# A change to a kernel

A Trainium2 kernel in raw Bass. Each change is traced through the code before it is run; then its result is given, and at the end why.

## The inputs

From the reference program:

~~~python
D_MODEL = 1024
BATCH = 1
SEQ = 512
DEPTH = 1
D_MIX = D_MODEL
HEAD_SIZE = 64
RWKV_DIM = D_MIX // 2
RWKV_HEADS = RWKV_DIM // HEAD_SIZE
POOL_DIM = D_MIX - RWKV_DIM
POOL_WINDOWS = (2, 4, 8, 16)
POOL_GROUPS = len(POOL_WINDOWS)
POOL_GROUP_DIM = POOL_DIM // POOL_GROUPS
DECAY_LORA = max(32, int(round(1.8 * D_MODEL ** 0.5 / 32)) * 32)
AAA_LORA = max(32, int(round(1.8 * D_MODEL ** 0.5 / 32)) * 32)
GATE_LORA = max(32, int(round(0.6 * D_MODEL ** 0.8 / 32)) * 32)
N_DIR = 2
RWKV_IN = 3 * RWKV_DIM + N_DIR * DECAY_LORA + N_DIR * AAA_LORA + GATE_LORA
D_IN = RWKV_IN + POOL_DIM
RWKV_SPLITS = (RWKV_DIM, 2 * RWKV_DIM, 3 * RWKV_DIM,
               3 * RWKV_DIM + N_DIR * DECAY_LORA,
               3 * RWKV_DIM + N_DIR * DECAY_LORA + N_DIR * AAA_LORA)
GN_EPS = 64e-5
RMS_EPS = 1e-5
N_KEYS = 128
N_EXPERTS = N_KEYS * N_KEYS
PEER_HEADS = 8
PEER_TOPK = 16
PEER_QDIM = 256
PEER_KHALF = PEER_QDIM // 2
PEER_BLOCK = 128
DEPTH_2 = 2
CHUNK = 64
def setup_inputs(seed=0):
    out = dict(first_inputs(seed))
    for name, value in second_inputs(seed + 1).items():
        if name != "x":
            out[name + "_2"] = value
    return out
def setup_inputs(seed=0):
    import zlib
    import numpy as np
    out = dict(_drawn_inputs(seed))
    spreads = {}
    factors = {'mem_norm_2': 8.0,
     'gla_gate_b_2': 3.506,
     'gla_out_norm_2': 13.565,
     'mem_qk_norm_2': 8.0,
     'conv_b_2': 2.848}
    for name, (base, spread) in spreads.items():
        noise = np.random.default_rng([zlib.crc32(name.encode()), seed]).standard_normal(out[name].shape)
        drawn = base * np.exp(spread * noise) if base else spread * noise
        out[name] = __import__('jax').numpy.asarray(drawn.astype(out[name].dtype))
    for name, factor in factors.items():
        out[name] = (out[name] * factor).astype(out[name].dtype)
    return out
~~~

## The kernel

This version passes the check below. Parts that the changes do not touch are left out, as marked.

~~~python
from contextlib import ExitStack
from itertools import islice
import concourse.bass as bass
from concourse import mybir
F32 = mybir.dt.float32
BF16 = mybir.dt.bfloat16
F16 = mybir.dt.float16
GATE_SCALE = 2.0 ** 15
U32 = mybir.dt.uint32
I32 = mybir.dt.int32
ALU = mybir.AluOpType
ACT = mybir.ActivationFunctionType
AX = mybir.AxisListType.X
P = 128
ALIGN = 256
S = 512
ST = S // P
D = 1024
DT = D // P
HEAD = 64
RW = 512
RT = RW // P
# ... lines 23 to 26 left out
T_R, T_K, T_V, T_WD, T_AD, T_GD, T_POOL = 0, 4, 8, 12, 13, 14, 16
# ... lines 28 to 62 left out
    def __init__(self):
        self.taken, self.apart, self.stale = [], [], []
    def semaphore(self, nc, name):
        self.taken.append(nc.alloc_semaphore(name=name))
        return self.taken[-1]
# ... lines 68 to 76 left out
    stream.order, stream.slots = order, 6
# ... lines 78 to 85 left out
def col(c, name, at=0, n=1, parts=P):
    first = COLUMN_AT[name] + at
    return c.cols[0:parts, first:first + n]
class Constants:
    def __init__(self, nc, c, columns):
        self.nc, self.c, self.columns = nc, c, columns
        self.loaded = c.semaphore(nc, "const_loaded")
        self.zeroed = c.semaphore(nc, "const_zeroed")
        self.heads_zeroed = c.semaphore(nc, "const_heads_zeroed")
        self.ones_made = c.semaphore(nc, "const_ones_made")
# ... lines 96 to 136 left out
def three_passes(nc, out, w_high, w_low, x_high, x_low, start, stop):
    nc.tensor.matmul(out, w_high.bitcast(F32R), x_high.bitcast(F32R), start=start, stop=False)
    nc.tensor.matmul(out, w_high.bitcast(F32R), x_low.bitcast(F32R), start=False, stop=False)
    return nc.tensor.matmul(out, w_low.bitcast(F32R), x_high.bitcast(F32R), start=False, stop=stop)
def fill(nc, c, bank, n):
    for _ in range(n):
        nc.tensor.matmul(bank[:, 0:2 * P], c.ident[:, :].bitcast(BF16)[:, 0:P], c.ones[:, :].bitcast(BF16), start=True, stop=True)
class SplitWeights:
    RAW = 4
    def __init__(self, nc, c, ctx, name, w, per_piece, pieces, turn, width=P, raw=None, side=None, split=2, order=None):
# ... lines 147 to 151 left out
        self.raw = ring("raw", self.RAW) if raw is None else raw
        self.high, self.low = ring("high", self.SPLIT), ring("low", self.SPLIT)
        self.loaded = [c.semaphore(nc, f"{name}_loaded{r}") for r in range(self.RAW)]
        self.high_made = c.semaphore(nc, f"{name}_high_made")
        self.low_made = c.semaphore(nc, f"{name}_low_made")
        self.wait_met = c.semaphore(nc, f"{name}_pool_wait_met")
        self.used = c.semaphore(nc, f"{name}_used")
# ... lines 159 to 166 left out
    def make_high(self, dve, i, b):
        dve.wait_ge(self.loaded[b % self.RAW], (i * (self.turn // self.RAW) + b // self.RAW) * 16 + 16)
        dve.wait_ge(self.used, i * self.turn + b + 1)
        take_high(self.nc, self.high[:, b % self.SPLIT, :, :], self.raw[:, b % self.RAW, :, :]).then_inc(self.high_made, 1)
    def begin_low(self, pool):
        pool.sem_inc(self.low_made, self.RAW)
    def make_low(self, pool, i, b):
        pool.wait_ge(self.high_made, i * self.turn + b + 1)
        pool.sem_inc(self.wait_met, 1)
        s, r = b % self.SPLIT, b % self.RAW
        take_low(self.nc, self.low[:, s, :, :], self.raw[:, r, :, :], self.high[:, s, :, :]).then_inc(self.low_made, 1)
# ... lines 178 to 188 left out
    def products(self, pe, i, b, out, x_high, x_low, rows=lambda k: P, ready=None):
# ... lines 190 to 206 left out
class LateNorm:
    def __init__(self, nc, c, name, sq, total, log, inv=None, eps=EPS, refined=False, before=None, bank=None):
        ctx = self.room = ExitStack() if before is None else before.room
        def sb(x, shape):
            return ctx.enter_context(nc.sbuf_tensor(f"{name}_{x}", shape, F32, side="right", align_bytes=ALIGN))
        def sem(x):
            return c.semaphore(nc, f"{name}_{x}")
        self.nc, self.c, self.gain, self.eps, self.refined = nc, c, name, eps, refined
        self.sq, self.total, self.log = sq, total, log
        if before is None:
            self.high, self.low = sb("high", [P, DT, S]), sb("low", [P, DT, S])
# ... lines 218 to 223 left out
        self.inv = sb("inv", [P, S])[:, :] if inv is None else inv
        self.bias_set, self.high_made, self.low_made = sem("bias_set"), sem("high_made"), sem("low_made")
        self.squared, self.added, self.summed, self.rooted = sem("squared"), sem("added"), sem("summed"), sem("rooted")
# ... lines 227 to 239 left out
    def square(self, act, k):
        if k >= 2:
            act.wait_ge(self.added, max(k - 2, 1))
        self.nc.scalar.activation(self.sq[:, k % 2, :], self.c.x[:, k, :], ACT.Square).then_inc(self.squared, 1)
# ... lines 244 to 249 left out
        before = self.total if k >= 2 else self.sq[:, 0, :]
        self.nc.vector.tensor_tensor(self.total, before, self.sq[:, k % 2, :], ALU.add).then_inc(self.added, 1)
    def sum(self, pe):
        pe.wait_ge(self.added, DT - 1)
        self.nc.tensor.matmul(self.ps[:, :], self.c.ones[:, :], self.total, start=True, stop=True).then_inc(self.summed, 1)
    def root(self, act):
        act.wait_ge(self.bias_set, 1)
        act.wait_ge(self.summed, 1)
        self.nc.scalar.activation(self.log, self.ps[:, :], ACT.Ln, scale=1.0 / D, bias=self.bias[:, 0:1]).then_inc(self.rooted, 1)
        act.wait_ge(self.rooted, 1)
        self.nc.scalar.activation(self.inv, self.log, ACT.Exp, scale=-0.5).then_inc(self.rooted, 1)
    def refine(self, dve):
# ... lines 262 to 271 left out
class Stream:
    def __init__(self, nc, c, name, sources, raw):
        self.nc, self.name, self.sources, self.raw = nc, name, sources, raw
# ... lines 275 to 278 left out
        self.loaded = [c.semaphore(nc, f"{name}_loaded{r}") for r in range(len(raw))]
        self.high_made = c.semaphore(nc, f"{name}_high_made")
        self.low_made = c.semaphore(nc, f"{name}_low_made")
        self.wait_met = c.semaphore(nc, f"{name}_pool_wait_met")
        self.used = c.semaphore(nc, f"{name}_used")
        self.early = {}
    def split_into(self, ctx, slots, side=None):
        columns = max(n * w for _, n, w in self.sources)
        self.slots = slots
        self.high, self.low = (ctx.enter_context(self.nc.sbuf_tensor(f"{self.name}_{x}", [P, slots, columns], F32, side=side, align_bytes=ALIGN))
                               for x in ("high", "low"))
# ... lines 290 to 306 left out
    def make_high(self, dve, b):
        dve.wait_ge(self.loaded[b % len(self.raw)], self.landed[b])
        if b >= self.slots:
            dve.wait_ge(self.used, b - self.slots + 1)
        take_high(self.nc, self.high_of(b), self.raw_of(b)).then_inc(self.high_made, 1)
    def make_low(self, pool, b):
        pool.wait_ge(self.high_made, b + 1)
        pool.sem_inc(self.wait_met, 1)
        take_low(self.nc, self.low_of(b), self.raw_of(b), self.high_of(b)).then_inc(self.low_made, 1)
# ... lines 316 to 336 left out
def packed_parts(n):
    parts, at = [], n * P
# ... lines 339 to 353 left out
def residual_split(nc, c, name, stream, k_tiles, parts, high, low, begun=0, whole=None, rows=lambda k: P, late=None, following=None, ahead=0, store=None, shared=False):
# ... lines 355 to 360 left out
        ps = [ctx.enter_context(nc.psum_tensor(f"{name}_ps{s}", [P, S], F32)) for s in range(banks)]
# ... lines 362 to 473 left out
    return SplitWeights(nc, c, ctx, name, w, DT, 1, UP_SLOTS, raw=room, side="right")
UP_SLOTS = 4
class DownPieces:
    PARTS = 3
    def __init__(self, nc, weights, w):
# ... lines 479 to 494 left out
    def make_high(self, dve, j):
        b, up = self.first + j, self.up
        dve.wait_ge(up.loaded[b % up.RAW], b // up.RAW * 16 + 16)
        dve.wait_ge(up.used, b + 1)
        take_high(self.nc, self.place(up.high, j), self.place(up.raw, j)).then_inc(up.high_made, 1)
    def make_low(self, pool, j):
        b, up = self.first + j, self.up
        pool.wait_ge(up.high_made, b + 1)
        pool.sem_inc(up.wait_met, 1)
        take_low(self.nc, self.place(up.low, j), self.place(up.raw, j), self.place(up.high, j)).then_inc(up.low_made, 1)
def feed_forward(nc, c, name, weights, down, late, conv, ff_high, ff_low, after=None, following=None, ahead=0, store=None):
    slots = UP_SLOTS
# ... lines 507 to 510 left out
    with ExitStack() as ctx:
# ... lines 512 to 514 left out
        ps = [ctx.enter_context(nc.psum_tensor(f"{name}_ps{s}", [P, S], F32)) for s in range(slots)]
        down_ps = [ctx.enter_context(nc.psum_tensor(f"{name}_down_ps{s}", [P, S], F32)) for s in range(banks)]
        scaled = c.semaphore(nc, f"{name}_scaled")
# ... lines 518 to 662 left out
def tile3(a, i):
    return a[:, bass.ds(i, 1), :].rearrange("p a t -> p (a t)")
def mixer_in(nc, c, columns, x_t, w, p_t, o, room, keep, pool_w, inv_count, tanh_w, ups):
    slots = 4
# ... lines 667 to 670 left out
    late = LateNorm(nc, c, "norm1", c.y[:, 0:2, :], c.y[:, 2, :], c.y[:, 3, :], eps=RMS_EPS, refined=True)
    with late.room, ExitStack() as ctx:
        weights = SplitWeights(nc, c, ctx, "in_w", w, DT, 1, slots, split=4, order=order)
# ... lines 674 to 679 stand in the diff
        sums = room[:, 4 * span:6 * span].rearrange("p (n s) -> p n s", s=span)
        pool_weights = room[:, 6 * span:6 * span + 4 * P].rearrange("p (g n) -> p g n", n=P)
        tile_of = lambda t: o[:, t - T_POOL, :] if t >= T_POOL else p_t[:, t, :]
        pooled, per = c.h[:, 0:4, :], c.h[:, 4:8, :]
        ps = [ctx.enter_context(nc.psum_tensor(f"in_ps{s}", [P, S], F32)) for s in range(slots)]
# ... lines 685 to 687 left out
        scaled = c.semaphore(nc, "in_scaled")
# ... lines 689 to 701 left out
        with nc.Block() as block:
# ... lines 703 to 732 left out
            def _(pool):
                def begin_low(n):
                    pool.wait_ge(begun_high[1], n + 1)
                    pool.sem_inc(weights.wait_met, 1)
                    take_low(nc, part(weights.low, 1, n), part(weights.raw, 1, n), part(weights.high, 1, n)).then_inc(begun_low[1], 1)
# ... lines 738 to 741 left out
                nc.gpsimd.memset(padded[:, :, :], 0.0).then_inc(pool_cleared, 1)
# ... lines 743 to 750 stand in the diff
            @block.tensor
# ... lines 752 to 758 stand in the diff
                        if k % (DT // 2) == 0:
                            pe.wait_ge(begun_low[s], k // (DT // 2) + 1)
                        mm = three_passes(nc, ps[s][:, :], weights.high[:, s, k, :], weights.low[:, s, k, :],
# ... lines 762 to 772 stand in the diff
                            pe.wait_ge(pool_loaded, 32)
# ... lines 774 to 778 left out
                fill(nc, c, pool_ps[0], 24)
            @block.scalar
            def _(act):
# ... lines 782 to 785 left out
                def begin_high(s, n):
                    act.wait_ge(weights.loaded[s] if n else begun_loaded[s], 16)
                    nc.scalar.activation(part(weights.high, s, n).bitcast(F32R), part(weights.raw, s, n), ACT.Copy).then_inc(begun_high[s], 1)
                act.wait_ge(const.loaded, 16)
# ... lines 790 to 795 left out
                part_high(3)
# ... lines 797 to 803 stand in the diff
                for j, tile in enumerate(order):
                    act.wait_ge(scaled, j + 1)
# ... lines 806 to 811 left out
                    if j == order.index(T_WD) + 1:
                        act.wait_ge(shifted, j)
                        nc.scalar.activation(tanh_w, p_t[:, T_WD, :], ACT.Tanh)
# ... lines 815 to 820 left out
            def _(dve):
# ... lines 822 to 848 left out
                def begin_low(n):
                    dve.wait_ge(begun_high[0], n + 1)
                    nc.vector.tensor_tensor(part(weights.low, 0, n).bitcast(F32R), part(weights.raw, 0, n), part(weights.high, 0, n),
                                            ALU.subtract).then_inc(begun_low[0], 1)
                late.begin(dve)
                const.heads(dve)
                dve.wait_ge(const.loaded, 16)
                nc.vector.tensor_tensor(keep[:, :], col(c, "mu0", 0, IN_TILES), col(c, "mu1", 0, IN_TILES),
# ... lines 857 to 862 left out
                late.part_low(dve, 2)
# ... lines 864 to 874 stand in the diff
                    i, s = j // slots, j % slots
                    weights.wait_tile(dve, i, s)
                    nc.vector.tensor_tensor(ps[s][:, :], ps[s][:, :], late.inv, ALU.mult).then_inc(scaled, 1)
                    weights.ahead(weights.make_high, dve, i, s, i == steps - 1)
# ... lines 879 to 882 left out
                    nc.vector.scalar_tensor_tensor(out=out[:, 1:S], in0=ps[s][:, 0:S - 1], scalar=col(c, "mu0", tile),
# ... lines 884 to 890 left out
class Steps:
    def __init__(self, sem, names, start=0):
        self.sem, self.names, self.next, self.start = sem, names, 0, start
    def begin(self, engine):
        engine.sem_inc(self.sem, self.start)
    def ends(self, instruction, name):
        assert self.names[self.next % len(self.names)] == name, (self.names[self.next % len(self.names)], name)
        self.next += 1
        return instruction.then_inc(self.sem, 1)
    def wait(self, engine, turn, name):
        engine.wait_ge(self.sem, turn * len(self.names) + self.names.index(name) + 1 + self.start)
    def wait_before(self, engine, turn):
        engine.wait_ge(self.sem, turn * len(self.names) + self.start)
# ... lines 904 to 910 stand in the diff
            return c.semaphore(nc, f"scan_{name}")
        self.nc, self.c, self.p_t, self.kk, self.lw, self.a, self.kd = nc, c, p_t, kk, lw, a, kd
        self.restart = sb("restart", [P, S])
        self.g, self.gt = p_t[:, T_GD, :], p_t[:, T_WD, :]
        self.ez, self.ek, self.bb = (sb(x, [P, S]) for x in ("ez", "ek", "bb"))
        self.q = [sb("q", [P, S])[:, :], c.y[:, 8, :]]
# ... lines 917 to 922 stand in the diff
        mats = ["Lt0", "Lt1", "L0", "L1", "zk0", "zk1", "qb0", "qb1", "qk0", "qk1"]
# ... lines 924 to 932 left out
        for n in range(ST):
# ... lines 934 to 940 stand in the diff
        self.pool_s = [Steps(sem(f"pool_done{d}"), pool_names) for d in range(2)]
# ... lines 942 to 957 left out
    def decay_pool(self, pool, d, m):
        nc, g, gt, ez, f, mid = self.nc, self.g, self.gt, self.ez, self.f, self.mid
# ... lines 960 to 962 left out
        middle = slice(P // 2, P // 2 + 1)
# ... lines 964 to 970 left out
            done.ends(nc.gpsimd.tensor_tensor(chunks(gt), chunks(g), chunks(g)[:, :, middle].to_broadcast([P, ST, P]), ALU.subtract), "gt")
            done.ends(nc.gpsimd.tensor_copy(mid[:, :], flat(chunks(g)[:, :, middle])), "middle")
# ... lines 973 to 976 left out
            done.ends(nc.gpsimd.tensor_tensor(chunks(gt), centre.to_broadcast([P, ST, P]), chunks(ez[:, :]), ALU.subtract), "gt")
            done.ends(nc.gpsimd.tensor_tensor(mid[:, :], flat(chunks(g)[:, :, P - 1:P]), flat(centre), ALU.subtract), "middle")
        done.wait(pool, m, "middle")
        here, there = (slice(0, ST - 1), slice(1, ST)) if d == 0 else (slice(1, ST), slice(0, ST - 1))
        last = slice(P - 1, P) if d == 0 else slice(0, 1)
        done.ends(nc.gpsimd.tensor_tensor(f[d][:, here], flat(chunks(gt)[:, here, last]), mid[:, there], ALU.add), "f")
        done.ends(nc.gpsimd.tensor_tensor(ez[:, :], gt, decay, ALU.subtract), "gz")
    def prepare_pool(self, pool, d, m):
        nc, q, bb, ek = self.nc, self.q[d], self.bb, self.ek
        act_s, pool_s = self.act_s[d], self.pool_s[d]
        act_s.wait(pool, m, "eq")
        pool.sem_inc(self.met, 1)
# ... lines 989 to 999 stand in the diff
        if at == (2, 0):
            pool_s.wait(act, m, "gt")
            act_s.ends(nc.scalar.activation(self.q[d], gt, ACT.Exp, scale=-EXP_MINUS_HALF), "eq")
        if at == (2, 1):
            act_s.ends(nc.scalar.activation(self.ek[:, :], gt, ACT.Exp, scale=EXP_MINUS_HALF), "ek")
        if at == (3, 0):
# ... lines 1006 to 1011 stand in the diff
        if at == (0, 1):
            if other[1] >= 0:
                self.pool_s[other[0]].wait(dve, other[1], "gz")
# ... lines 1015 to 1020 stand in the diff
    with ExitStack() as ctx:
        def sb(name, shape):
            return ctx.enter_context(nc.sbuf_tensor(f"gates_{name}", shape, F32))
# ... lines 1024 to 1030 stand in the diff
        ps = ctx.enter_context(nc.psum_tensor("gates_ps", [P, 4, S], F32))
        pb = ctx.enter_context(nc.psum_tensor("gates_pb", [P, RT, S], F32))
        squared, length_summed, bounded, rooted = sem("squared"), sem("length_summed"), sem("bounded"), sem("rooted")
# ... lines 1034 to 1042 stand in the diff
            @block.scalar
            def _(act):
# ... lines 1045 to 1056 stand in the diff
                    nc.scalar.activation(a[:, n, :], ps[:, at % 4, :], ACT.Sigmoid, bias=col(c, "a0", n)).then_inc(drained, 1)
                    if at + 1 < RT:
                        square(at + 1)
                    if at % 2:
# ... lines 1061 to 1063 left out
                        nc.scalar.activation(kd[:, m, :], a[:, m, :], ACT.Identity, scale=col(c, "k_a", m), bias=less_k_a[:, m:m + 1]).then_inc(damped, 1)
                for at, n in enumerate(paired, first_decay):
                    act.wait_ge(product, at + 1)
                    nc.scalar.activation(lw[:, n, :], ps[:, at % 4, :], ACT.Sigmoid, bias=col(c, "w0", n)).then_inc(drained, 1)
                    if at == first_decay:
                        for x in range(2):
                            nc.scalar.activation(low[:, x, :], p_t[:, T_GD + x, :], ACT.Sigmoid).then_inc(low_ready, 1)
                nc.scalar.preload_act_table_set("natural_log_exp_and_others")
                root(0)
# ... lines 1073 to 1078 stand in the diff
            @block.gpsimd
            def _(pool):
# ... lines 1081 to 1087 stand in the diff
                def length_of(m):
                    pe.wait_ge(squared, m + 1)
                    nc.tensor.matmul(pb[:, m, :], c.ones64[:, :], sq[:, m, :], start=True, stop=True).then_inc(length_summed, 1)
                def gate_tile(n):
                    pe.wait_ge(drained, n - 3)
                    m = n % RT
                    cols = slice(m * P, (m + 1) * P)
# ... lines 1095 to 1116 left out
                for m in range(RT):
                    pe.wait_ge(bounded, m + 1)
# ... lines 1119 to 1125 stand in the diff
                    m = n % RT
                    if n < RT:
                        dve.wait_ge(damped, m + 1)
                    else:
                        dve.wait_ge(drained, 2 * m + 2)
                        nc.vector.tensor_scalar(kd[:, n, :], a[:, n, :], col(c, "k_a", m), less_k_a[:, m:m + 1], ALU.mult, ALU.add).then_inc(key_damped, 1)
                        dve.wait_ge(key_damped, m + 1)
                    nc.vector.tensor_tensor(kd[:, n, :], kd[:, n, :], p_t[:, T_K + m, :], ALU.mult).then_inc(key_made, 1)
                def pair(m):
                    dve.wait_ge(key_made, 2 * m + 2)
                    nc.vector.tensor_tensor(ksum[:, m, :], kd[:, m, :], kd[:, RT + m, :], ALU.add).then_inc(pair_added, 1)
                    dve.wait_ge(pair_added, m + 1)
# ... lines 1138 to 1152 stand in the diff
                    key(m)
                    pair(m)
                    if m == 1:
                        for n in range(RT):
                            dve.wait_ge(length_summed, n + 1)
                            nc.vector.tensor_scalar(length[:, n, :], pb[:, n, :], 1e-24, None, ALU.max).then_inc(bounded, 1)
                dve.wait_ge(ahead.made, 3)
                dve.wait_ge(drained, first_decay + 1)
# ... lines 1161 to 1172 stand in the diff
    order = [(t, p) for p in range(2) for t in range(banks)] + [(t, p) for t in range(banks, DT) for p in range(2)]
    pieces = len(order)
    prime_at = (pieces - 4, pieces - 2)
    with ExitStack() as ctx:
        def sb(x, shape):
            return ctx.enter_context(nc.sbuf_tensor(f"gn_{x}", shape, F32))
        def sem(x):
            return c.semaphore(nc, f"gn_{x}")
# ... lines 1181 to 1183 left out
        sq, log, inv, step = (sb(x, [P, 2, S]) for x in ("sq", "log", "inv", "step"))
        dev = ctx.enter_context(nc.psum_tensor("gn_dev", [P, 2, S], F32))
        var = ctx.enter_context(nc.psum_tensor("gn_var", [P, 2, S], F32))
        ps = [ctx.enter_context(nc.psum_tensor(f"{name}_ps{s}", [P, S], F32)) for s in range(banks)]
        eps_set, centre_made, centred, squared, spread, rooted = (
            sem(x) for x in ("eps_set", "centre_made", "centred", "squared", "spread", "rooted"))
# ... lines 1190 to 1193 left out
        with nc.Block() as block:
# ... lines 1195 to 1264 left out
            def _(act):
                def square(m):
                    act.wait_ge(centred, m + 1)
                    if m >= 2:
                        act.wait_ge(refined, 3 * (m - 2) + 1)
                    nc.scalar.activation(sq[:, m % 2, :], dev[:, m % 2, :], ACT.Square).then_inc(squared, 1)
                def root(m):
# ... lines 1272 to 1304 left out
            def _(dve):
# ... lines 1306 to 1309 left out
                def refine(m):
# ... lines 1311 to 1369 left out
def mixer_scan(nc, c, ahead, p_t, kk, lw, a, kd, o, back):
    pw = c.h[:, 0:2, :].rearrange("p a (c s) -> p (a c) s", s=P)
    square = c.h[:, 2:4, :].rearrange("p a (c s) -> p (a c) s", s=P)
    units = lambda x: x.rearrange("p a (c s) -> p (a c) s", s=P)
    zk_t = units(p_t[:, T_WD:T_WD + 2, :])
    with ExitStack() as ctx:
        def sb(name, shape):
            return ctx.enter_context(nc.sbuf_tensor(f"scan_{name}", shape, F32))
        def two(name, shape):
            return [sb(f"{name}{d}", shape) for d in range(2)]
        z, kb, bb, q, f, state = ahead.ez, ahead.ek, ahead.bb, ahead.q, ahead.f, ahead.state
# ... lines 1381 to 1390 left out
        ps = [ctx.enter_context(nc.psum_tensor(f"scan_ps{n}", [P, 4, P], F32)) for n in range(8)]
        kinds, s_met = ahead.kinds, ahead.met
        pe_s, dve_s, act_s, pool_s = ahead.pe_s, ahead.dve_s, ahead.act_s, ahead.pool_s
        pair = lambda x: x.rearrange("p c (a d) -> p c a d", a=2)
        chunk_at = lambda d, n: n if d == 0 else ST - 1 - n
        to = [{"zk": zk_t, "qb": qb_t[d], "qk": qk_t[d]} for d in range(2)]
        nothing = lambda at: None
        half = [slice(0, HEAD), slice(HEAD, P)]
# ... lines 1399 to 1405 left out
        with nc.Block() as block:
# ... lines 1407 to 1412 left out
                    pool_s[d].ends(nc.gpsimd.tensor_tensor(inverse_t[:, :, :], square[:, :, HEAD:P], units_, ALU.add), "Tt")
                    dve_s[d].wait(pool, m, "L1")
                    pool.sem_inc(s_met, 1)
                    pool_s[d].ends(nc.gpsimd.tensor_tensor(pw[:, :, 0:HEAD], pw[:, :, 0:HEAD], units_, ALU.subtract), "less")
# ... lines 1417 to 1471 left out
            def _(dve):
# ... lines 1473 to 1486 left out
                def solve(d, m, beside):
# ... lines 1488 to 1496 left out
                    for h in range(2):
# ... lines 1498 to 1503 stand in the diff
                        done.ends(nc.vector.tensor_tensor(mine, pair(c_bank[h][second_half[d], :, :]), mine, ALU.add), f"X{h}")
# ... lines 1505 to 1691 left out
def peer_scores(nc, c, weights, late, keys_t, scores, topk, ahead):
    slots = WQ_SLOTS
    tiles = 2 * HEADS
    first_unit = 2
    with ExitStack() as ctx:
        keys = ctx.enter_context(nc.sbuf_tensor("wq_keys", [P, slots, KEYS], F32))
        q = ctx.enter_context(nc.sbuf_tensor("wq_q", [P, slots, S], F32))
        ps = [ctx.enter_context(nc.psum_tensor(f"wq_ps{s}", [P, S], F32)) for s in range(slots)]
        pk = [ctx.enter_context(nc.psum_tensor(f"wq_scores{s}", [P, ST, KEYS], F32)) for s in range(2)]
        loaded = [c.semaphore(nc, f"wq_keys_loaded{s}") for s in range(slots)]
# ... lines 1702 to 1788 left out
class TopK:
    def __init__(self, nc, c, ctx, scores, idx, gate):
        half = 2 * HEADS
        def sb(name, shape, dt=F32):
            return ctx.enter_context(nc.sbuf_tensor(f"topk_{name}", shape, dt))
# ... lines 1794 to 1797 left out
        self.less = c.y[:, 0:4, :].rearrange("p a (r k) -> p (a r) k", k=KEYS)
# ... lines 1799 to 1872 left out
    def numbers(self, dve, t, pause=lambda: None):
# ... lines 1874 to 1882 left out
        square = lambda x: x[:, :, :].rearrange("p h (a b) -> p h a b", a=TOPK)
# ... lines 1884 to 1926 left out
        def sb(name, shape):
            return ctx.enter_context(nc.sbuf_tensor(f"mem_{name}", shape, F32))
        def sem(name):
            return c.semaphore(nc, f"mem_{name}")
        sq = sb("sq", [P, DT, MEM])
        log = sb("log", [P, MEM])
        inv = sb("inv", [P, MEM])
        inv_t = sb("inv_t", [P, MT])
        eps = sb("eps", [P, 1])
        scaled, scaled_made = ahead.scaled, ahead.scaled_made
        wk = [ahead.key_weights, sb("wk1", [P, 2, DT, P])[:, :, :, :]]
        wv = [sb(f"wv{n}", [P, DT, MEM]) for n in range(2)]
        key_sq, key_log, key_inv = ([sb(f"key_{x}{n}", [P, 2, MEM]) for n in range(2)] for x in ("sq", "log", "inv"))
# ... lines 1940 to 1949 left out
        squared, summed, logged, rooted = sem("squared"), sem("summed"), sem("logged"), sem("rooted")
        root_turned, root_kept = sem("root_turned"), sem("root_kept")
        key_done, key_copied, key_rooted, key_squared, key_summed, key_logged, key_raised, key_normed, key_kept = (
            sem(f"key_{x}") for x in ("done", "copied", "rooted", "squared", "summed", "logged", "raised", "normed", "kept"))
# ... lines 1954 to 2089 left out
        self.scaled = [blocks[:, :, 1:3, :], blocks[:, :, 0:4:3, :]]
        self.loaded = c.semaphore(nc, "mem_loaded")
# ... lines 2092 to 2137 left out
        def sb(name, shape):
            return ctx.enter_context(self.nc.sbuf_tensor(f"expert_{name}", shape, F32, side="right", align_bytes=ALIGN))
# ... lines 2140 to 2174 left out
        def sb(name, shape, dt=F32):
            return ctx.enter_context(nc.sbuf_tensor(f"eu_{name}", shape, dt))
        def sem(name):
            return c.semaphore(nc, f"eu_{name}")
# ... lines 2179 to 2352 left out
                def make_high(i, b):
                    act.wait_ge(used, i * BODY + b + 1)
                    for n in range(2):
                        act.wait_ge(u_turned, i * (2 * BODY) + 2 * b + n + 1 + 4)
                        nc.scalar.activation(high[b % SLOTS][:, 4 * n:4 * n + 4, :].bitcast(F32R), ps_u[n][:, :, :], ACT.Copy).then_inc(high_made, 1)
# ... lines 2358 to 2465 left out
        def sb(name, shape, dt=F32):
            return ctx.enter_context(nc.sbuf_tensor(f"ev_{name}", shape, dt))
        def sem(name):
            return c.semaphore(nc, f"ev_{name}")
# ... lines 2470 to 2582 left out
                def make_low(i, b):
                    dve.wait_ge(high_made, i * per + b + 1)
                    nc.vector.tensor_tensor(low[b % SLOTS][:, :, :].bitcast(F32R), raw[:, b % 4, :, :], high[b % SLOTS][:, :, :], ALU.subtract).then_inc(low_made, 1)
                    dve.wait_ge(w_high_made, i * per + b + 1)
                    nc.vector.tensor_tensor(w_low[b % SLOTS][:, :].bitcast(F32R), weighed[b % 2][:, :], w_high[b % SLOTS][:, :], ALU.subtract).then_inc(w_low_made, 1)
# ... lines 2588 to 2649 left out
        def sb(name, shape):
            return ctx.enter_context(nc.sbuf_tensor(f"da_{name}", shape, F32))
        def sem(name):
            return c.semaphore(nc, f"da_{name}")
# ... lines 2654 to 2811 left out
                def square(h):
                    act.wait_ge(taken, h + 1)
                    nc.scalar.activation(sq[:, :], out[:, :], ACT.Square).then_inc(squared, 1)
                def root(h):
                    act.wait_ge(normed, h + 1)
                    nc.scalar.activation(sq[:, :], po[h % 2][:, :], ACT.Ln, scale=1.0 / P, bias=c.eps[:, 0:1]).then_inc(logged, 1)
                    act.wait_ge(logged, h + 1)
                    nc.scalar.activation(inv[:, :], sq[:, :], ACT.Exp, scale=-0.5).then_inc(rooted, 1)
# ... lines 2820 to 2846 left out
        def sb(x, shape):
            return ctx.enter_context(nc.sbuf_tensor(f"{name}_{x}", shape, F32, align_bytes=ALIGN))
        def sem(x):
            return c.semaphore(nc, f"{name}_{x}")
# ... lines 2851 to 3084 left out
        def sb(name, shape):
            return ctx.enter_context(nc.sbuf_tensor(f"qkv_{name}", shape, F32, side="right", align_bytes=ALIGN))
        def sem(name):
            return c.semaphore(nc, f"qkv_{name}")
# ... lines 3089 to 3348 left out
    def __init__(self, nc, c, sq, inv, gain, banks, total, name):
        self.nc, self.c, self.sq, self.inv, self.gain, self.banks, self.total = nc, c, sq, inv, gain, banks, total
        self.squared, self.normed, self.logged, self.rooted, self.y_made = (
            c.semaphore(nc, f"{name}_{x}") for x in ("squared", "normed", "logged", "rooted", "y_made"))
    def square(self, act, h, a):
        _, rows, _ = out_place(h, a)
        self.nc.scalar.activation(self.sq[rows, a, :], self.banks(h, a)[rows, :], ACT.Square).then_inc(self.squared, 1)
    def sum(self, pe, h):
        for a in range(2):
            _, rows, _ = out_place(h, a)
            mm = self.nc.tensor.matmul(self.total, self.c.ones[rows, :], self.sq[rows, a, :], start=(a == 0), stop=(a == 1))
        mm.then_inc(self.normed, 1)
# ... lines 3361 to 3369 left out
def gla_attention(nc, c, columns, qk, v, r, log_a, output_gates, late, projection, gain, kept_banks):
# ... lines 3371 to 3373 left out
    with ExitStack() as ctx:
        def sb(name, shape, dt=F32):
            return ctx.enter_context(nc.sbuf_tensor(f"gla_{name}", shape, dt))
        def sem(name):
            return c.semaphore(nc, f"gla_{name}")
# ... lines 3379 to 3393 left out
        sq = sb("sq", [P, 2, S])
# ... lines 3395 to 3421 left out
        with nc.Block() as block:
# ... lines 3423 to 3553 left out
            def _(act):
# ... lines 3555 to 3569 left out
                def root(h):
# ... lines 3571 to 3697 left out
def build(nc, a, out):
    with ExitStack() as ctx:
        def sb(name, shape, dt=F32):
            return ctx.enter_context(nc.sbuf_tensor(name, shape, dt))
# ... lines 3702 to 3720 left out
        for layer in range(2):
            with ExitStack() as weights_room:
# ... lines 3723 to 3728 left out
                else:
                    sum_room = weights_room.enter_context(ExitStack())
                    with nc.sbuf_tensor("at1_mem_q", [P, 2, S], F32) as mem_q, nc.sbuf_tensor("at1_r", [P, GH, S], F32) as r, \
                            nc.sbuf_tensor("gla_gain", [P, 4, 2], F32) as gain, ExitStack() as tail_room:
# ... lines 3733 to 3740 left out
                with nc.sbuf_tensor(f"ff_high{layer}", [P, FT, S], F32) as ff_high, nc.sbuf_tensor(f"ff_low{layer}", [P, FT, S], F32) as ff_low:
# ... lines 3742 to 3752 left out
def mixed_onto_residual(nc, c, name, stream, k_tiles, rows=lambda k: P, late=None, following=None, shared=False):
    with ExitStack() as ctx:
        high, low = (ctx.enter_context(nc.sbuf_tensor(f"{name}_y_{x}", [P, k_tiles, S], F32, align_bytes=ALIGN)) for x in ("high", "low"))
        raw = ctx.enter_context(nc.sbuf_tensor(f"{name}_raw", [P, 2, k_tiles // 2 * P], F32))
        stream.raw[2:] = [raw[:, n, :] for n in range(2)]
        residual_split(nc, c, name, stream, k_tiles, 2, high, low, begun=2, whole=c.y, rows=rows, late=late, following=following, shared=shared)
def mixer(nc, c, a):
    with ExitStack() as ctx:
        def sb(name, shape):
            return ctx.enter_context(nc.sbuf_tensor(f"mix_{name}", shape, F32))
# ... lines 3763 to 3766 left out
        p_t = first.enter_context(nc.sbuf_tensor("mix_p", [P, T_POOL, S], F32))
        wu, au, gu, tanh_w = c.y[:, 8, :], c.y[:, 9, :], c.y[:, 0:2, :], c.y[:, 2, :]
        with nc.sbuf_tensor("in_keep", [P, IN_TILES], F32) as keep:
            mixer_in(nc, c, a["columns"], a["x"], a["w_in"], p_t, o, kept.rearrange("p a s -> p (a s)"), keep, a["pool_w"], a["inv_count"], tanh_w, ((au, a["ra_up"]), (wu, a["rw_up"]), (gu, a["rg_up"])))
# ... lines 3771 to 3777 stand in the diff
        retire_semaphores(c)
# ... lines 3779 to 3784 left out
def experts(nc, c, a, late, weights, lasting):
    act_d = nc.dram_tensor("expert_act", [KEYS, P, DENSE], F32).ap()
    g_d = nc.dram_tensor("expert_gates", [DENSE // CHUNK, P, KEYS, CHUNK], F32).ap()
    with ExitStack() as ctx:
        def sb(name, shape, dt=F32):
            return ctx.enter_context(nc.sbuf_tensor(f"expert_{name}", shape, dt))
# ... lines 3791 to 3796 left out
        with nc.sbuf_tensor("norm2_unit_high", [P, DT, S], F32, align_bytes=ALIGN) as c.h_high, \
                nc.sbuf_tensor("norm2_unit_low", [P, DT, S], F32, align_bytes=ALIGN) as c.h_low:
# ... lines 3799 to 3820 left out
class OutputGates(Stream):
    SLOTS = 4
    def __init__(self, nc, c, w):
        half = DT // 2
        sources = [packed_columns(w, p * half, (p + 1) * half, packed_parts(n)) for n in range(PACKED) for p in range(2)]
        super().__init__(nc, c, "glar", sources, [c.h[:, n, :] for n in range(3)] + [c.y[:, 8, :]])
        self.slots = self.SLOTS
# ... lines 3828 to 3835 left out
def project_gla(nc, c, a, stream, begun, late, output_gates, qk, v, spare, mem_q, log_a):
# ... lines 3837 to 3847 left out
    with ExitStack() as ctx:
        def sb(name, shape):
            return ctx.enter_context(nc.sbuf_tensor(f"glav_{name}", shape, F32, side="right", align_bytes=ALIGN))
        def sem(name):
            return c.semaphore(nc, f"glav_{name}")
# ... lines 3853 to 3869 left out
        with nc.Block() as block:
# ... lines 3871 to 3973 left out
            def _(pe):
                def tile(u):
                    kind = kinds[u][0]
                    m, parts = 16 if kind == "gl" else P, len(pieces_of[u])
# ... lines 3978 to 3988 left out
                def values(n):
                    p, kk = n // half, n % half
# ... lines 3991 to 4028 left out
        def sb(name, shape):
            return ctx.enter_context(nc.sbuf_tensor(f"at{layer}_{name}", shape, F32))
# ... lines 4031 to 4058 left out
def layout(np, i):
# ... lines 4060 to 4066 left out
    fill = 2 * P - GATE
# ... lines 4068 to 4151 left out
~~~

## The check

Each version is built for the chip and then run in the instruction-level simulator with its race detector on. The run must end, and the outputs must be finite and agree with the reference within bounds. A version can fail by a data race, a semaphore race, a deadlock, NaN or inf, wrong values, a read of memory that it has not written, or a refusal by the build. The simulator fills memory that was never written with NaN and refuses most reads of bytes that still belong to an earlier tile.

## Change 1, to the kernel above

~~~diff
--- before.py
+++ after.py
@@ -674,6 +674,7 @@
         const = Constants(nc, c, columns)
         begun_loaded = [c.semaphore(nc, f"in_begun_loaded{s}") for s in range(2)]
         begun_high = [c.semaphore(nc, f"in_begun_high_made{s}") for s in range(2)]
+        next_high = c.semaphore(nc, "in_next_high_made")
         begun_low = [c.semaphore(nc, f"in_begun_low_made{s}") for s in range(2)]
         part = lambda x, s, n: x[:, s, n * (DT // 2):(n + 1) * (DT // 2), :]
         padded = room[:, 0:4 * span].rearrange("p (g s) -> p g s", s=span)
@@ -743,8 +744,6 @@
                 for s in range(2):
                     pool.wait_ge(begun_low[s], 2)
                 pool.sem_inc(weights.low_made, 2)
-                for b in range(2, slots):
-                    weights.make_low(pool, 0, b)
                 with pool.Fori(0, steps - 1) as i:
                     for s in range(slots):
                         weights.ahead(weights.make_low, pool, i, s, False)
@@ -752,7 +751,7 @@
             def _(pe):
                 weights.begin_products(pe)
                 pe.wait_ge(const.ones_made, 2)
-                fill(nc, c, ps[2], 12)
+                fill(nc, c, ps[2], 20)
                 for k in range(DT):
                     pe.wait_ge(late.low_made, k + 1)
                     for s in range(2):
@@ -762,11 +761,21 @@
                                           late.high[:, k, :], late.low[:, k, :], start=(k == 0), stop=(k == DT - 1))
                         if k == DT - 1:
                             mm.then_inc(weights.used, 1)
-                late.sum(pe)
+                        if k == s == 0:
+                            fill(nc, c, ps[2], 8)
                 for j in range(2, IN_TILES):
                     if j >= slots:
                         pe.wait_ge(shifted, j - slots + 1)
-                    weights.products(pe, j // slots, j % slots, ps[j % slots][:, :], late.high, late.low)
+                    if j == 2:
+                        pe.wait_ge(weights.low_made, j + 1 + weights.RAW)
+                        for k in range(DT):
+                            mm = three_passes(nc, ps[j][:, :], weights.high[:, j, k, :], weights.low[:, j, k, :],
+                                              late.high[:, k, :], late.low[:, k, :], start=(k == 0), stop=(k == DT - 1))
+                            if k == 5:
+                                late.sum(pe)
+                        mm.then_inc(weights.used, 1)
+                    else:
+                        weights.products(pe, j // slots, j % slots, ps[j % slots][:, :], late.high, late.low)
                     if j in product_behind:
                         g = product_behind[j]
                         if g == 0:
@@ -797,7 +806,12 @@
                 begin_high(1, 1)
                 for k in range(4, DT):
                     part_high(k)
-                for k in range(DT):
+                for b in range(2, slots):
+                    act.wait_ge(weights.loaded[b], 16)
+                    nc.scalar.activation(weights.high[:, b, :, :].bitcast(F32R), weights.raw[:, b, :, :], ACT.Copy).then_inc(next_high, 1)
+                    for k in range((b - 2) * 2, (b - 2) * 2 + 2):
+                        late.square(act, k)
+                for k in range(4, DT):
                     late.square(act, k)
                 late.root(act)
                 act.wait_ge(scale_made, 2)
@@ -864,11 +878,15 @@
                 begin_low(1)
                 for k in range(3, DT):
                     late.part_low(dve, k)
-                dve.sem_inc(weights.high_made, 2)
+                dve.wait_ge(begun_low[1], 2)
                 for k in range(DT):
                     late.add_square(dve, k)
-                    if k in (2, 4):
-                        weights.make_high(dve, 0, k // 2 + 1)
+                    if k in (1, 3):
+                        b = 2 + k // 2
+                        dve.wait_ge(next_high, b - 1)
+                        nc.vector.tensor_tensor(weights.low[:, b, :, :].bitcast(F32R), weights.raw[:, b, :, :], weights.high[:, b, :, :],
+                                                ALU.subtract).then_inc(weights.low_made, 1)
+                dve.sem_inc(weights.high_made, slots)
                 late.refine(dve)
                 steps_of_pool = pool_steps()
                 for j, tile in enumerate(order):
@@ -904,7 +922,7 @@
 LEVELS = 6
 class ScanAhead:
     KINDS = ("Lt", "L", "zk", "qb", "qk")
-    def __init__(self, nc, c, ctx, p_t, kk, lw, a, kd):
+    def __init__(self, nc, c, ctx, p_t, kk, lw, a, kd, roots):
         def sb(name, shape):
             return ctx.enter_context(nc.sbuf_tensor(f"scan_{name}", shape, F32))
         def sem(name):
@@ -917,6 +935,8 @@
         self.mid = sb("mid", [P, ST])
         self.f = [sb(f"f{d}", [P, ST]) for d in range(2)]
         self.state = sb("state", [P, 2, P])
+        self.roots = roots
+        self.scaled = sem("key_scaled")
         self.upper, self.lower, self.unit = (sb(x, [P, HEAD]) for x in ("block_upper", "block_lower", "block_unit"))
         self.filled, self.made, self.met = sem("filled"), sem("constants_made"), sem("pool_wait_met")
         kinds = self.kinds = self.KINDS
@@ -934,7 +954,7 @@
             dve_names += [f"sa{n}"] + ([] if n else ["z_t"]) + ([f"decayed{n}", f"state{n}"] if n < ST - 1 else [])
         tail = ["low0", "low1", "U"] + [x for x in levels if x[0] == "E"] + ["Y0", "Y1"] + ["out%d" % n for n in range(ST)]
         act_names = [["eq", "ek", "ez", "f", "zn", "bn", "kn"] + (["vn"] if d == 0 else []) + tail for d in range(2)]
-        pool_names = ["e", "gt", "middle", "f", "gz", "q", "ka", "bb", "kb", "Tt", "less"]
+        pool_names = ["e", "gt", "middle", "f", "gz", "q", "ka", "kb", "bb", "Tt", "less"]
         self.pe_s = [Steps(sem(f"products_done{d}"), pe_names[d]) for d in range(2)]
         self.dve_s = [Steps(sem(f"vector_done{d}"), dve_names) for d in range(2)]
         self.act_s = [Steps(sem(f"scalar_done{d}"), act_names[d]) for d in range(2)]
@@ -989,11 +1009,12 @@
         pool_s.ends(nc.gpsimd.tensor_tensor(q, tile3(self.p_t, T_R + m), q, ALU.mult), "q")
         act_s.wait(pool, m, "ek")
         pool.sem_inc(self.met, 1)
-        pool_s.ends(nc.gpsimd.tensor_tensor(bb[:, :], tile3(self.kk, m), tile3(self.a, d * RT + m), ALU.mult), "ka")
+        pool_s.ends(nc.gpsimd.tensor_tensor(bb[:, :], tile3(self.a, d * RT + m), ek[:, :], ALU.mult), "ka")
         pool_s.wait(pool, m, "ka")
-        pool_s.ends(nc.gpsimd.tensor_tensor(bb[:, :], bb[:, :], ek[:, :], ALU.mult), "bb")
-        pool_s.wait(pool, m, "bb")
         pool_s.ends(nc.gpsimd.tensor_tensor(ek[:, :], tile3(self.kd, d * RT + m), ek[:, :], ALU.mult), "kb")
+        pool.wait_ge(self.scaled, m + 1)
+        pool.sem_inc(self.met, 1)
+        pool_s.ends(nc.gpsimd.tensor_tensor(bb[:, :], tile3(self.kk, m), bb[:, :], ALU.mult), "bb")
     def prepare_act(self, act, d, m, at):
         nc, gt, ez = self.nc, self.gt, self.ez
         act_s, pool_s = self.act_s[d], self.pool_s[d]
@@ -1006,6 +1027,8 @@
             pool_s.wait(act, m, "gz")
             act_s.ends(nc.scalar.activation(ez[:, :], ez[:, :], ACT.Exp, scale=-EXP_MINUS_HALF), "ez")
             act_s.ends(nc.scalar.activation(self.f[d][:, :], self.f[d][:, :], ACT.Exp, scale=-EXP_MINUS_HALF), "f")
+    def scale_key(self, m):
+        self.nc.vector.tensor_tensor(tile3(self.kk, m), tile3(self.kk, m), self.roots[:, m, :], ALU.mult).then_inc(self.scaled, 1)
     def prepare_dve(self, dve, d, m, at):
         ez, other = self.ez, self.before(d, m)
         done = self.dve_s[d]
@@ -1015,6 +1038,7 @@
             done.ends(self.nc.vector.tensor_tensor_scan(self.g, self.restart[:, :], tile3(self.lw, d * RT + m), 0.0, ALU.mult, ALU.add), "g")
         if at == (4, 0):
             self.act_s[d].wait(dve, m, "ez")
+            dve.wait_ge(self.scaled, m + 1)
             done.ends(self.nc.vector.scalar_tensor_tensor(out=ez[:, :], in0=tile3(self.kk, m), scalar=-1.0, in1=ez[:, :],
                                                           op0=ALU.mult, op1=ALU.mult), "z")
 def mixer_gates(nc, c, p_t, tanh_w, ups, kk, lw, a, kd, gate, bonus, ahead):
@@ -1024,7 +1048,7 @@
         def sem(name):
             return c.semaphore(nc, f"gates_{name}")
         wu, au, gu = ups
-        length, inv = sb("length", [P, RT, S]), sb("inv", [P, RT, S])
+        length, inv = sb("length", [P, RT, S]), ahead.roots
         less_k_a = sb("less_k_a", [P, RT])
         sq, ksum = c.h[:, 0:RT, :], c.h[:, RT:2 * RT, :]
         low = sb("low", [P, 2, S])
@@ -1034,9 +1058,9 @@
         low_ready, product, drained = sem("low_ready"), sem("product"), sem("drained")
         less_made, key_damped, key_made, pair_added, pair_made, pair_summed, bonus_made = (
             sem(x) for x in ("less_k_a_made", "key_damped", "key_made", "pair_added", "pair_made", "pair_summed", "bonus_made"))
-        stepped, key_rooted = sem("root_stepped"), sem("key_rooted")
+        stepped, key_rooted, key_begun = sem("root_stepped"), sem("key_rooted"), sem("key_begun")
         first_decay, first_gate, tiles = 2 * RT, 4 * RT, 5 * RT
-        half = lambda x, n: x[:, 2 * n:2 * n + 2, :]
+        parts = (slice(0, 1), slice(1, 2), slice(2, RT))
         paired = [d * RT + m for m in range(RT) for d in range(2)]
         damped = sem("damped")
         with nc.Block() as block:
@@ -1045,12 +1069,13 @@
                 def square(m):
                     nc.scalar.activation(sq[:, m, :], p_t[:, T_K + m, :], ACT.Square, scale=col(c, "k_k", m)).then_inc(squared, 1)
                 def root(n):
-                    act.wait_ge(bounded, 2 * n + 2)
-                    nc.scalar.activation(half(inv, n), half(length, n), ACT.Ln).then_inc(rooted, 1)
+                    x = parts[n]
+                    act.wait_ge(bounded, x.stop)
+                    nc.scalar.activation(inv[:, x, :], length[:, x, :], ACT.Ln).then_inc(rooted, 1)
                     act.wait_ge(rooted, 3 * n + 1)
-                    nc.scalar.activation(half(inv, n), half(inv, n), ACT.Exp, scale=-0.5).then_inc(rooted, 1)
+                    nc.scalar.activation(inv[:, x, :], inv[:, x, :], ACT.Exp, scale=-0.5).then_inc(rooted, 1)
                     act.wait_ge(rooted, 3 * n + 2)
-                    nc.scalar.activation(half(sq, n), half(inv, n), ACT.Square).then_inc(rooted, 1)
+                    nc.scalar.activation(sq[:, x, :], inv[:, x, :], ACT.Square).then_inc(rooted, 1)
                 square(0)
                 for at, n in enumerate(paired):
                     act.wait_ge(product, at + 1)
@@ -1073,6 +1098,7 @@
                 for at in ((2, 0), (2, 1), (3, 0)):
                     ahead.prepare_act(act, 0, 0, at)
                 root(1)
+                root(2)
                 for n in range(first_gate, tiles):
                     act.wait_ge(product, n + 1)
                     nc.scalar.activation(gate[:, n - first_gate, :], ps[:, n % 4, :], ACT.Copy).then_inc(drained, 1)
@@ -1081,7 +1107,6 @@
                 ahead.constants(pool)
                 ahead.decay_pool(pool, 0, 0)
                 pool.wait_ge(key_made, 2)
-                pool.wait_ge(key_rooted, 1)
                 ahead.prepare_pool(pool, 0, 0)
             @block.tensor
             def _(pe):
@@ -1119,7 +1144,7 @@
                     pe.wait_ge(pair_made, m + 1)
                     nc.tensor.matmul(pb[:, m, :], c.ones64[:, :], ksum[:, m, :], start=True, stop=True).then_inc(pair_summed, 1)
                 pe.wait_ge(drained, first_gate + 1)
-                fill(nc, c, ps[:, 0, :], 32)
+                fill(nc, c, ps[:, 0, :], 20)
             @block.vector
             def _(dve):
                 def key(n):
@@ -1138,15 +1163,15 @@
                     nc.vector.scalar_tensor_tensor(out=ksum[:, m, :], in0=ksum[:, m, :], scalar=col(c, "r_k", m), in1=p_t[:, T_R + m, :],
                                                    op0=ALU.mult, op1=ALU.mult).then_inc(pair_made, 1)
                 def refine(n):
-                    t = half(sq, n)
+                    x = parts[n]
+                    t = sq[:, x, :]
                     dve.wait_ge(rooted, 3 * n + 3)
-                    nc.vector.scalar_tensor_tensor(out=t, in0=half(length, n), scalar=-0.5, in1=t, op0=ALU.mult, op1=ALU.mult).then_inc(stepped, 1)
-                    for m in (2 * n, 2 * n + 1):
-                        nc.vector.scalar_tensor_tensor(out=kk[:, m, :], in0=p_t[:, T_K + m, :], scalar=col(c, "k_k", m), in1=inv[:, m, :],
-                                                       op0=ALU.mult, op1=ALU.mult).then_inc(stepped, 1)
-                    dve.wait_ge(stepped, 3 * n + 3)
-                    nc.vector.scalar_tensor_tensor(out=half(kk, n), in0=t, scalar=1.5, in1=half(kk, n), op0=ALU.add, op1=ALU.mult).then_inc(key_rooted, 1)
+                    nc.vector.scalar_tensor_tensor(out=t, in0=length[:, x, :], scalar=-0.5, in1=t, op0=ALU.mult, op1=ALU.mult).then_inc(stepped, 1)
+                    dve.wait_ge(stepped, n + 1)
+                    nc.vector.scalar_tensor_tensor(out=inv[:, x, :], in0=t, scalar=1.5, in1=inv[:, x, :], op0=ALU.add, op1=ALU.mult).then_inc(key_rooted, 1)
                 nc.vector.tensor_scalar(less_k_a[:, :], col(c, "k_a", 0, RT), -1.0, 1.0, ALU.mult, ALU.add).then_inc(less_made, 1)
+                for m in range(RT):
+                    nc.vector.tensor_scalar(kk[:, m, :], p_t[:, T_K + m, :], col(c, "k_k", m), None, ALU.mult).then_inc(key_begun, 1)
                 dve.wait_ge(less_made, 1)
                 for m in range(RT):
                     key(RT + m)
@@ -1161,12 +1186,15 @@
                 dve.wait_ge(low_ready, 1)
                 ahead.prepare_dve(dve, 0, 0, (0, 1))
                 refine(0)
+                dve.wait_ge(key_begun, RT)
                 dve.wait_ge(key_rooted, 1)
+                ahead.scale_key(0)
                 ahead.prepare_dve(dve, 0, 0, (4, 0))
                 for m in range(RT):
                     dve.wait_ge(pair_summed, m + 1)
                     nc.vector.tensor_tensor(bonus[:, m, :], pb[:, m, :], p_t[:, T_V + m, :], ALU.mult).then_inc(bonus_made, 1)
                 refine(1)
+                refine(2)
 def norm_and_out(nc, c, name, forward, backward, gate, bonus, y_high, y_low, w_out, late, following):
     banks, slots = 3, 4
     spans = ((RT, DT), (0, RT))
@@ -1498,6 +1526,8 @@
                         mine = first_half[d]
                         pe_s[d].wait(dve, m, f"C{h}")
                         done.ends(nc.vector.tensor_copy(square[mine, ST * h:ST * h + ST, HEAD:P], c_bank[h][mine, :, 0:HEAD]), f"C{h}")
+                    if d == 0 and m + 1 < RT:
+                        ahead.scale_key(m + 1)
                     for h in range(2):
                         mine = rhs[d][second_half[d], :, h:4:2, :]
                         pe_s[d].wait(dve, m, f"X{h}")
@@ -3771,7 +3801,7 @@
         with ExitStack() as inner:
             kk, lw, decay_a, kd = (inner.enter_context(nc.sbuf_tensor(f"mix_{n}", [P, t, S], F32))
                                    for n, t in (("kk", RT), ("lw", 2 * RT), ("a", 2 * RT), ("kd", 2 * RT)))
-            ahead = ScanAhead(nc, c, inner, p_t, kk, lw, decay_a, kd)
+            ahead = ScanAhead(nc, c, inner, p_t, kk, lw, decay_a, kd, o)
             mixer_gates(nc, c, p_t, tanh_w, (wu, au, gu), kk, lw, decay_a, kd, gate, bonus, ahead)
             mixer_scan(nc, c, ahead, p_t, kk, lw, decay_a, kd, o, c.y[:, 0:RT, :])
         first.close()
~~~

### Trace

1. Hunks in order.
- `mixer_in`: new semaphore `next_high`; Pool loses `make_low` for b=2,3; PE fills of `ps[2]` become 20+8; tile j=2 is written out with `late.sum` after k=5; ACT makes `weights.high` for b=2,3; DVE makes `weights.low` for b=2,3 and increments `low_made`; `high_made` gets one `sem_inc` of 4.
- `ScanAhead`: `roots` and `scaled`; Pool names "kb" and "bb" swap; `ka` is now a·ek, and `bb` multiplies by `kk`; `scale_key`; DVE "z" waits for `scaled`.
- `mixer_gates`: `inv` becomes `roots`, that is `o`; roots come in parts 0:1, 1:2, 2:4; unscaled `kk` is made early under `key_begun`; the final fill is 20.
- `mixer_scan`: `scale_key(m + 1)` in `solve(0, m)`. `mixer` passes `o`.

2. Highs for b=2,3. ACT waits `weights.loaded[b]` ≥ 16, reads `raw[b]`, writes `high[b]`, increments `next_high` to 1, then 2. DVE at k=1 has b=2 and waits `next_high` ≥ 1; at k=3 it has b=3 and waits ≥ 2. Raw data reaches DVE through ACT's wait. The copy to F32R uses the same form as `begin_high`. Both slots exist, since `split=4`.

3. Can ACT and DVE block each other? ACT order: high 2, squares 0,1, high 3, squares 2,3, squares 4..7. Square 2 waits `added` ≥ 1, which `add_square(1)` supplies after square 1. DVE's k=1 low needs only high 2, already issued. Square 4 waits `added` ≥ 2, supplied by k=2. DVE at k=3 needs high 3, issued before square 2. Square 7 waits `added` ≥ 5, from k=5. No cycle.

4. `high_made` was 2+1+1 and is now `sem_inc(..., slots)` = 4. It is a sequencer increment, so does anyone take 1..4 as evidence of data? Pool's first remaining `make_low(i=1, b=0)` waits 5, met only by a real DVE `make_high`. That `make_high` waits for `used` before replacing the high. PE reads slots 2,3 on `low_made`, which follows `next_high`. Closed.

5. `low_made`. Increments: Pool's 4 in `begin_low` (`sem_inc(self.low_made, self.RAW)`), Pool's 2 after both `begun_low` waits, DVE's 1 for b=2 and 1 for b=3. The two engines are not ordered around Pool's 2. PE at j=2 waits 2+1+4=7. Without DVE the sum is 6; without Pool's 2 it is 4+2=6. So 7 needs Pool's 2 and DVE's first low. j=3 waits 8, which is everything. Both PE waits prove the right data in either order.

6. Other waiters on `low_made` would be raw reloads; their lines are left out. The bias of RAW suggests that the load of b=4 waits 5 and b=5 waits 6. Value 5 could come from DVE's low 2 before Pool's 2. Is raw slot 0 free then? DVE made the two parts of slot 0 itself. Slot 1 was read by Pool, and the new `dve.wait_ge(begun_low[1], 2)` comes before the loop, so both Pool parts are finished. VectorE is a strict FIFO by the Trainium skill's TensorE page, but its VectorE page warns that a following op can read stale data without a semaphore. Here the later low waits for its operands and completes after the earlier slot-0 reads, with several VectorE instructions between. So bytes are safe in either arrival order. Whether the detector dislikes wait 5 being reachable by two increments cannot be settled from the printed lines; this remains the main risk.

7. The same new DVE wait: Pool's part n=1 of slot 1 needs `begun_high[1]` ≥ 2. ACT issues `begin_high(1, 1)` before its squares. None of those printed lines waits for DVE's loop. Closed.

8. PE: `late.sum` at k=5 of j=2 waits `added` ≥ 7. DVE reaches it without any product of tile 2, and ACT's squares likewise. It writes `self.ps`, the norm's own tensor, while the `ps[2]` group stays open; `first_mm` in another bank does not clear its bits by the PSUM page of the Trainium skill. The fills write `ps[2]` before its group opens, and the group's k=0 has `start=True`. `mm` after the loop is the k=7 matmul, so `used` is incremented once.

9. Gates. `kk[m]` is k·k_k for all four m, then `key_begun` = 4. Root n writes `inv[x]` by Ln (rooted 3n+1), Exp (3n+2), and Square into `sq[x]` (3n+3). `bounded` waits are x.stop = 1, 2, 4; `bounded` n+1 follows `length_summed` n+1, so PE is finished with that part of `sq`. `refine(n)` waits 3n+3; `stepped` counts one per call: 1, 2, 3. Result inv·(1.5−0.5·length·inv²) equals the old Newton step before the key factor. `rooted` and `stepped` totals agree.

10. Is `o` free for roots? `mixer_in` put pool tiles 16..19 in `o[:, 0..3]`. The scan receives `o` whole as its forward output, so nothing that must outlive the scan's writes can sit in the tiles it writes. `o[:, m, :]` with m up to 3 has shape [P, S], as roots need. Refine fills each part before the gates block ends. The scan's write of `o[m]` occurs in turn m, after `scale_key(m)`, since "z" waits `scaled` ≥ m+1.

11. `scaled`: gates raise it to 1; `solve(0,m)` raises it to m+2 for m=0,1,2, total 4. Unit (1,0) needs 1, (0,1) and (1,1) need 2, (1,3) needs 4. With units alternating, (0,m+1) is prepared beside `solve(1,m)`, after `solve(0,m)` has issued the scaling. That schedule sits in left-out lines, but `before(d, m)` and the double-direction buffers fit it. The in-place multiply of `kk[m+1]` precedes every reader, since both "z" and Pool's "bb" wait.

12. Pool: `ka` writes bb = a·ek after "ek"; `pool_s.wait(..., "ka")` precedes both kb's overwrite of `ek` and bb's in-place product. The name list matches call order q, ka, kb, bb, so `ends` does not assert. Waits by name shift with the list. A hidden reader that waits only "kb" for `bb` would be early; those lines are left out, and "bb" now implies "kb". All operands are SBUF F32, legal for GpSimd.

13. Pool in gates drops its `key_rooted` wait; the `scaled` wait replaces it, with DVE waiting `key_begun` ≥ 4 and `key_rooted` ≥ 1 first. `scale_key(0)` needs `root(0)`, which ACT issues before its first `prepare_act`. No cycle with Pool's "gt". Space shrinks by `gates_inv`, 8 KiB per partition.

14. Weighing. No certain fault appears in deadlock, values, or unwritten reads. The riskiest access is the raw reload under a `low_made` fed by two engines; `dve.wait_ge(begun_low[1], 2)` protects its bytes. A semaphore race report there is the first alternative, and a hidden "kb" wait the second. The forecast is that the version passes.

Verdict before the run: it passes the check (chance of passing: 62 in 100).

### Result

The version failed with a semaphore race.

~~~text
SemaphoreRace: DVE (I-912) increments semaphore 113:in_w_low_made from 6 to 7 and is not ordered after SP (I-72)'s wait for it >= 5, which can be met by Pool (I-134) (incremented it to 6) and also by this update: on hardware the wait may pass after either.
~~~

## Trying a fix

Step 6 found this fault: its predicted `wait 5` is SP (I-72)'s wait. Pool (I-134) reaches 6, and DVE (I-912) adds 7 unordered with either. DVE's `begun_low[1]` wait protects bytes only; it must wait for Pool's increments of `low_made`.

~~~diff
--- before.py
+++ after.py
@@ -879,5 +879,5 @@
                 for k in range(3, DT):
                     late.part_low(dve, k)
-                dve.wait_ge(begun_low[1], 2)
+                dve.wait_ge(weights.low_made, weights.RAW + 2)
                 for k in range(DT):
                     late.add_square(dve, k)
~~~

Waiting for 4 + 2 = 6 orders both DVE increments after Pool's increments, hence after what waits for 5 or 6 count. Pool adds 2 only after both `begun_low` waits, so the old protection remains. Pool's next increment needs `high_made` 5, from a DVE instruction behind both lows. The new risk is a left-out Pool line that needs DVE's square loop, which looks unlikely; a second fault in the gates or scan could still show. Chance of passing: 80 in 100.

The patched version passed the check.

The pass confirms the one-line wait for 6. It cures the fault, because neither DVE increment can now precede Pool's 2; the patched version was not run on a chip. The cause's "DVE adds 7" is loose: DVE adds 1, from 6 to 7. The wait stands before the whole square loop, where the change's own wait for `begun_low[1]` stood. The forecast guessed at left-out Pool lines.

## Why change 1 failed

The message names a wait for 5 that Pool's increment or DVE's could meet. The rule behind it is that an increment which the wait did not count, but which can also meet it in place of one that the wait counted, must be ordered after that wait, or after the increments that the wait counted. `dve.wait_ge(begun_low[1], 2)` ordered DVE after Pool's subtracts, but not after the `sem_inc` behind them. Before the change, Pool's own `make_low` calls for b=2 and b=3 stood behind that `sem_inc` on one engine.

On a chip (not run) the bytes look safe. If SP's wait for 5 guards the reload of raw slot 0, as the `RAW` bias suggests, DVE itself read that slot earlier on a strict FIFO queue (TensorE page). Slot 1 is covered by the `begun_low[1]` wait. Likely only the checker objects, though SP's lines are not printed.

The trace in hindsight. Step 6 reached the exact wait, "value 5 could come from DVE's low 2 before Pool's 2", then called the detector's view unsettled, and step 14 weighed it as a pass. The check's own text lists a semaphore race as a failure of its own, apart from data races; safe bytes do not close it.

Step 5 was right about PE's waits: 7 is reached only with both Pool's 2 and DVE's first low. That argument does not carry over to a wait for 5, which Pool's 2 or DVE's first low meets alone.

The second suspicion, a reader of `bb` waiting only for "kb", did not materialise: the patched version keeps that order and passes.

To carry over. When a change moves some increments of a counting semaphore to another engine, list each wait value that partial sums can reach in different orders; if an increment that a wait did not count can also meet it in place of one that it counted, and is ordered neither after that wait nor after the increments that it counted, this check fails it even where every order leaves the right bytes.
